# A change to a kernel

A Trainium2 kernel in raw Bass for eight cores. Each change is traced through the code before it is run; then its result is given, and at the end why.

## The inputs

From the reference program:

~~~python
D_MODEL = 2048
BATCH = 1
SEQ = 128
DEPTH = 1
DEC_BATCH = 1
DEC_SEQ = 512
PAST_LEN = 128
GRID_W = 64
D_A = 1024
H_B = 32
HEAD_DIM = 64
D_B = H_B * HEAD_DIM
LORA_W = 96
LORA_A = 96
LORA_G = 256
N_DIR = 2
PEER_HEADS = 8
N_KEYS = 128
N_EXPERTS = N_KEYS * N_KEYS
D_KEY = 256
HALF_KEY = D_KEY // 2
PEER_TOPK = 16
TOKEN_BLOCK = 128
RMS_EPS = 1e-6
GN_EPS = 64e-5
IN_WIDTHS = (D_A, D_A, D_A, D_B, D_B, D_B, LORA_W, LORA_W, LORA_A, LORA_A, LORA_G, D_MODEL, D_MODEL)
D_IN = 3 * D_A + 3 * D_B + 2 * LORA_W + 2 * LORA_A + LORA_G + 2 * D_MODEL
kernel_name = "hybrid_conv_rwkv7_peer_prefix_dit"
_drawn_inputs = setup_inputs
def setup_inputs(seed: int = 0) -> dict:
    key = jax.random.key(seed)
    ks = iter(jax.random.split(key, 32))
    nrm = lambda shape, s: jax.random.normal(next(ks), shape, jnp.float32) * s
    L = DEPTH
    return {
        "x_prompt": nrm((BATCH, SEQ, D_MODEL), 1.0),
        "x_sample": nrm((DEC_BATCH, DEC_SEQ, D_MODEL), 1.0),
        "state_rwkv": nrm((DEC_BATCH, L, N_DIR, H_B, HEAD_DIM, HEAD_DIM), 0.5),
        "c": nrm((DEC_BATCH, D_MODEL), 1.0),
        "c_ctx": nrm((D_MODEL,), 1.0),
        "w_ada": nrm((L, D_MODEL, 6 * D_MODEL), 0.5 * D_MODEL ** -0.5),
        "b_ada": nrm((L, 6 * D_MODEL), 0.01),
        "norm1_g": 1.0 + nrm((L, D_MODEL), 0.1),
        "norm2_g": 1.0 + nrm((L, D_MODEL), 0.1),
        "w_in": nrm((L, D_MODEL, D_IN), D_MODEL ** -0.5),
        "conv_w": nrm((L, 3, D_A), 0.5),
        "w_out_a": nrm((L, D_A, D_MODEL), D_A ** -0.5),
        "w0": nrm((L, N_DIR, D_B), 1.0),
        "w_up": nrm((L, N_DIR, LORA_W, D_B), 0.5 * LORA_W ** -0.5),
        "a0": nrm((L, N_DIR, D_B), 0.1),
        "a_up": nrm((L, N_DIR, LORA_A, D_B), 0.5 * LORA_A ** -0.5),
        "g_up": nrm((L, LORA_G, D_B), LORA_G ** -0.5),
        "k_k": 0.85 + nrm((L, D_B), 0.05),
        "k_a": 1.0 + nrm((L, D_B), 0.05),
        "r_k": nrm((L, H_B, HEAD_DIM), 0.1),
        "ln_g": 1.0 + nrm((L, D_B), 0.1),
        "ln_b": nrm((L, D_B), 0.01),
        "w_o": nrm((L, D_B, D_MODEL), D_B ** -0.5),
        "w_mix": nrm((L, D_MODEL, D_MODEL), D_MODEL ** -0.5),
        "w_q": nrm((L, D_MODEL, PEER_HEADS * D_KEY), D_MODEL ** -0.5),
        "sub_keys": nrm((L, 2, PEER_HEADS, N_KEYS, HALF_KEY), HALF_KEY ** -0.5),
        "u_tab": nrm((L, N_EXPERTS, D_MODEL), D_MODEL ** -0.5),
        "v_tab": nrm((L, N_EXPERTS, D_MODEL), 0.5),
        "final_g": 1.0 + nrm((D_MODEL,), 0.1),
    }
def setup_inputs(seed=0):
    import zlib
    import numpy as np
    out = dict(_drawn_inputs(seed))
    spreads = {}
    factors = {'state_rwkv': 8.0, 'b_ada': 2.871, 'k_k': 26.677, 'ln_g': 4.888, 'ln_b': 47.477}
    for name, (base, spread) in spreads.items():
        noise = np.random.default_rng([zlib.crc32(name.encode()), seed]).standard_normal(out[name].shape)
        drawn = base * np.exp(spread * noise) if base else spread * noise
        out[name] = __import__('jax').numpy.asarray(drawn.astype(out[name].dtype))
    for name, factor in factors.items():
        out[name] = (out[name] * factor).astype(out[name].dtype)
    return out
~~~

## The kernel

This version passes the check below. Parts that the changes do not touch are left out, as marked.

~~~python
from contextlib import ExitStack
import numpy as np
import concourse.bass as bass
from concourse import mybir
F32 = mybir.dt.float32
F32R = mybir.dt.float32r
U32 = mybir.dt.uint32
ALU = mybir.AluOpType
ACT = mybir.ActivationFunctionType
AX = mybir.AxisListType
P = 128
N_CORES = 8
# ... lines 13 to 20 left out
HEAD = 64
# ... lines 22 to 25 left out
TOPK = 16
# ... lines 27 to 45 left out
UNITS = 2 * PAIRS
N_GROUPS = NJ // PAIRS
# ... lines 48 to 50 left out
class WeightStream:
    def __init__(self, nc, ctx, name, dram):
# ... lines 53 to 59 left out
        self.used = nc.alloc_semaphore(name + "_used")
# ... lines 61 to 64 left out
    def split_hi(self, act, r, slot):
# ... lines 66 to 68 left out
        act.activation(self.hi[:, slot, :], self.raw[:, slot, :], ACT.Copy).then_inc(self.hi_done, 1)
# ... lines 70 to 73 left out
    def products(self, pe, r, slot, out, x_hi, x_lo, columns):
        pe.wait_ge(self.lo_done, 2 * r + slot + 1)
        for k in range(UK):
            w_hi = self.hi[:, slot, k * P:(k + 1) * P]
            w_lo = self.lo[:, slot, k * P:(k + 1) * P]
            for n, (w, x) in enumerate(((w_hi, x_hi), (w_hi, x_lo), (w_lo, x_hi))):
                for bank, t0, t1 in columns:
                    last = pe.matmul(out[:, bank, 0:t1 - t0], w, x[:, slot * UK + k, t0:t1],
# ... lines 82 to 84 left out
def mod_tile(dve, m, tile, cond_rows, mod, prod, done, count):
    for g in range(2):
        if count + g:
            dve.wait_ge(done, count + g)
        dve.tensor_tensor_reduce(prod, tile, cond_rows[:, g, :], 1.0, 0.0, ALU.mult, ALU.add, mod[:, m, g:g + 1]
                                 ).then_inc(done, 1)
def modulation(nc, io, mod, cond_rows):
# ... lines 92 to 96 left out
    with ExitStack() as ctx:
        sb = lambda name, *shape: ctx.enter_context(nc.sbuf_tensor("m_" + name, [P, *shape], F32))
        sem = lambda name: nc.alloc_semaphore("m_" + name)
# ... lines 100 to 107 left out
        cond_done, part_done, copied, turned, mod_done, tile_done = (
            sem("cond_done"), sem("part"), sem("copied"), sem("turned"), sem("done"), sem("tile"))
# ... lines 110 to 127 left out
        def _(act):
# ... lines 129 to 131 left out
            for i in range(N):
# ... lines 133 to 135 left out
                act.activation(sums[:, i % 2, :], ps[:, i % 2, :], ACT.Copy).then_inc(copied, 1)
        @block.vector
        def _(dve):
# ... lines 139 to 156 left out
            dve.tensor_tensor(early, early, bias[:, 0:MOD_EARLY, None].to_broadcast((P, MOD_EARLY, 2)), ALU.add)
# ... lines 158 to 181 left out
def norm(nc, io, name, x, gain, scale, shift, out_hi, out_lo, x_dram):
    with ExitStack() as ctx:
        sb = lambda n, *shape: ctx.enter_context(nc.sbuf_tensor(name + n, [P, *shape], F32))
        sem = lambda n: nc.alloc_semaphore(name + n)
# ... lines 186 to 201 left out
        def _(act):
# ... lines 203 to 211 left out
            for k in range(KT):
                act.wait_ge(shifted, len(GROUPS) * (k + 1))
                act.activation(out_hi[:, k, :], out[:, k % 2, :], ACT.Copy).then_inc(hi_done, 1)
# ... lines 215 to 228 left out
        def _(dve):
            dve.wait_ge(loaded, 48)
            dve.tensor_scalar(amp[:], scale, 1.0, None, ALU.add).then_inc(amp_done, 1)
# ... lines 232 to 237 left out
            for k in range(KT):
# ... lines 239 to 242 left out
                for col, t0, t1 in GROUPS:
                    dve.tensor_scalar(out[:, k % 2, t0:t1], out[:, k % 2, t0:t1], amp[:, k, col:col + 1],
                                      shift[:, k, col:col + 1], ALU.mult, ALU.add).then_inc(shifted, 1)
# ... lines 246 to 250 left out
def in_scan_order(kind):
    bank, first, end = kind[-1]
# ... lines 253 to 255 left out
    return ((None, None, slice(0, n)), (bank, backward(x1, x1 + GRID_W), slice(n, n + GRID_W)),
            (bank, backward(own, own + OWN_S), slice(n + GRID_W, n + N_OWN)))
def project(nc, io, name, dram, tiles, x_hi, x_lo, late=None):
    with ExitStack() as ctx:
        sem = lambda n: nc.alloc_semaphore(name + n)
# ... lines 261 to 295 left out
        def _(act):
            for slot in range(2):
                ws.split_hi(act, 0, slot)
            for r in range(N):
# ... lines 300 to 307 left out
                for bank, src, dst in in_scan_order(columns):
                    if bank is None and len(columns) == 2:
                        last = act.activation(halves(out[:, s, dst]), ps[:, s, :, 0:HALF], func)
                    elif bank is None:
                        last = act.activation(out[:, s, dst], ps[:, s, 0, dst], func)
                    else:
                        last = act.activation(out[:, s, dst], ps[:, s, bank, src], func)
# ... lines 315 to 320 left out
        def _(dve):
# ... lines 322 to 331 left out
            if late:
# ... lines 333 to 335 left out
                dve.tensor_tensor(rest, rest, bias[:, MOD_EARLY:, None].to_broadcast((P, N_LATE, 2)), ALU.add)
TOK = 64
NS, NCH = 6, 12
CH_X0, CH_X1, CH_OWN_A, CH_Y, CH_OWN_B = range(7, 12)
STEPS_IN_CHAIN = 7
# ... lines 341 to 348 stand in the diff
OUT_STACKS = (4, 5)
WITH_READ = ((CH_X1, 0), (CH_OWN_A, 1), (CH_OWN_B, 2))
PREP_PE = ("w0", "w1", "a0", "a1", "sq0", "sq1", "cum00", "cum01", "cum10", "cum11")
PREP_ACT = ("square0", "square1", "sg0", "sg1", "aa0", "aa1", "log0", "log1", "root0", "root1",
# ... lines 353 to 359 stand in the diff
    return c // 2 - OUT_STACKS[0]
def state_of(c):
    return c if c < STEPS_IN_CHAIN else STEPS_IN_CHAIN
def rwkv(nc, io, s_stored):
    W = UNITS * HEAD
    with ExitStack() as ctx:
        def sb(name, *shape, dt=F32):
            return ctx.enter_context(nc.sbuf_tensor("r_" + name, [P, *shape], dt))
        sem = lambda name: nc.alloc_semaphore("r_" + name)
        masks, causal = sb("masks", LEVELS_DONE + 1, TOK), sb("causal", 2, TOK)
        ident, eye64 = sb("ident", P), sb("eye64", TOK)
        lm, head_ones, par = sb("lm", 2 * TOK), sb("head_ones", P), sb("par", NJ, 4)
# ... lines 372 to 376 left out
        aa, em, e_l, e_h = sb("aa", PAIRS, NV), sb("em", PAIRS, NCH, 2, TOK), sb("e_l", PAIRS, N_OUT), sb("e_h", 2, PAIRS, NCH)
        sg = sb("sg", NS, W)
        root = lambda p: em[:, p].rearrange("p c m t -> p (c m t)")[:, 0:NV]
        a_t, b_t, k_t = sb("a_t", PAIRS, NV), sb("b_t", PAIRS, NV), sb("k_t", PAIRS, NV)
        r_t, rkd = sb("r_t", 2, PAIRS, N_OUT), sb("rkd", PAIRS, N_OUT)
# ... lines 382 to 388 stand in the diff
        s_hat, z, s_a = sb("s_hat", 2, PAIRS, HEAD), sb("z", PAIRS, HEAD), sb("s_a", PAIRS, HEAD)
        from_b, s_out = sb("from_b", 4, PAIRS, HEAD), sb("s_out", PAIRS, HEAD)
        hop, c_q, c_stay = sb("hop", PAIRS, N_SUMS), sb("c_q", PAIRS, N_SUMS), sb("c_stay", PAIRS, 4)
        c_a, c_b = sb("c_a", PAIRS, 4), sb("c_b", PAIRS, 4)
        picked = sb("picked", 2, PAIRS, 2, NO)
        bank = ctx.enter_context(nc.psum_tensor("r_bank", [P, 6, 512], F32))
# ... lines 395 to 401 left out
        ml_done, xt_part, xt_ready, x_ready = sem("ml"), sem("xt_part"), sem("xt"), sem("x")
        mx_out, mx_in, add_out = sem("mx_out"), sem("mx_in"), sem("add_out")
# ... lines 404 to 411 left out
        after = lambda names, i, name: len(names) * i + names.index(name) + 1
# ... lines 413 to 417 left out
        half = lambda f: slice(f * TOK, (f + 1) * TOK)
        cols = lambda c: slice(c * TOK, (c + 1) * TOK)
        out_cols = lambda c: slice((c - CH_X1) * TOK, (c - CH_X1 + 1) * TOK)
# ... lines 421 to 423 left out
        PH = ((0, 0), (0, 1), (1, 0), (1, 1))
        HALF_V = NV // 2
        aux_low = aux[:, :, 0:HALF_V]
        pq_first = lambda s: 4 if s % 2 == 0 else 2
# ... lines 428 to 438 stand in the diff
                if i >= 2:
                    pe.wait_ge(sel_in, i - 1)
                if i:
                    wait_act(pe, i - 1, "em11")
            else:
                wait_act(pe, i, "sg0")
            for s in W_STACKS[n]:
                place = aux[:, s % 4 // 2, (s % 2) * W:(s % 2 + 1) * W].rearrange("p (a n) -> p a n", a=PAIRS)
# ... lines 447 to 476 left out
        def turn_pe(pe, i, s):
# ... lines 478 to 484 left out
            for k, src in enumerate((b_t, k_t, kv, a_t)):
                if s >= PQ_STACKS and k < K_V:
                    continue
                for p in range(PAIRS):
                    of = src[:, p, 1, s * P:(s + 1) * P] if k == K_V else src[:, p, s * P:(s + 1) * P]
                    last = pe.transpose(bank[:, k // 2, (k % 2) * W + p * P:(k % 2) * W + (p + 1) * P], of, ident[:])
            last.then_inc(t_out, 1)
        def products_pe(pe, i, s):
# ... lines 493 to 500 left out
            for p in range(PAIRS):
                for h in range(2):
                    for c in chunks_of(s):
                        f = c % 2
                        pe.matmul(bank[half(f), 2 + h, p * TOK:(p + 1) * TOK], k_t[half(h), p, cols(c)], a_t[half(h), p, cols(c)],
                                  start=True, stop=True)
            for n, left in enumerate((b_t, k_t)):
                for p in range(PAIRS):
                    for h in range(2):
                        for c in chunks_of(s) if s in OUT_STACKS else ():
                            f, t0 = c % 2, (1 + n) * P + p * TOK
                            pe.matmul(bank[half(f), 2 + h, t0:t0 + TOK], left[half(h), p, cols(c)],
                                      r_t[half(h), i % 2, p, out_cols(c)], start=True, stop=True)
            for p in range(PAIRS):
                for h in range(2):
                    for c in chunks_of(s):
                        last = pe.matmul(bank[half(c % 2), 4 + h, p * TOK:(p + 1) * TOK], b_t[half(h), p, cols(c)], a_t[half(h), p, cols(c)],
                                         start=True, stop=True)
            last.then_inc(b_out, 1)
        def first_w_pe(pe, i, n):
# ... lines 521 to 526 left out
            for s in (2 * n, 2 * n + 1):
                for p, h in PH:
                    for c in chunks_of(s):
                        f, at = c % 2, (s % 2) * W + unit(p, h).start
                        last = pe.matmul(bank[half(f), 4 + n % 2, at:at + HEAD], ka[half(f), s, q_of(p, h), :],
                                         tok[half(f), s, K_V, unit(p, h)], start=True, stop=True)
            last.then_inc(w_out, 1)
        def bonus_pe(pe, i):
            pe.wait_ge(w_in, N_W * (i + 1))
            for p in range(PAIRS):
                for slot in range(2):
                    at = slot * UNITS + 2 * p
                    last = pe.matmul(bank[:, 4, at:at + 2], rkd[:, p, slot * P:(slot + 1) * P], head_ones[:, 0:P:HEAD],
                                     start=True, stop=True)
            last.then_inc(bonus_out, 1)
# ... lines 542 to 578 stand in the diff
                pe.wait_ge(g_in, NS * i + s - 1)
            for p, h in PH:
                for c in chunks_of(s):
                    f = c % 2
                    place = bank[half(f), s % 2, :].rearrange("p (k n) -> p k n", k=2)[:, :, unit(p, h)]
                    last = pe.matmul(place, xt[half(f), s, q_of(p, h), :], tok[half(f), s, K_A:K_W + 1, unit(p, h)],
                                     start=True, stop=True)
            last.then_inc(g_out, 1)
# ... lines 587 to 598 stand in the diff
            tk = lambda f, k, p, h: tok[half(f), s, k, unit(p, h)]
            with_state = lambda f: 2 * s + f < STEPS_IN_CHAIN or 2 * s + f == CH_X1
            with_sum = lambda f: 2 * s + f <= CH_X1
            for p in range(PAIRS) if s < PQ_STACKS else ():
                for f, h in ((0, 0), (1, 1), (0, 1), (1, 0)):
# ... lines 604 to 613 left out
            for c, n in WITH_READ:
                if c // 2 == s:
                    f = c % 2
                    for p, h in PH:
                        place = (aux[half(h), 1, n * P + p * TOK:n * P + (p + 1) * TOK] if f else
                                 pq_bank(s, 1)[half(h), p * TOK:(p + 1) * TOK])
# ... lines 620 to 643 left out
        def outputs_pe(pe, i):
# ... lines 645 to 649 left out
            for p in range(PAIRS):
                for c, n in WITH_READ:
                    for h in range(2):
                        at = slot_of(c) * P + p * HEAD
                        last = pe.matmul(O_BANKS[h][half(c % 2), at:at + HEAD], read_t[half(h), n, p, :], state[c](h, p),
# ... lines 655 to 665 left out
        def prepare_act(act, k, i):
# ... lines 667 to 690 left out
            if k >= 6:
# ... lines 692 to 695 left out
                flat = em[:, p].rearrange("p c m t -> p c (m t)")
                if n == 0:
                    act.activation(by_half(flat[:, 0:8]), aux[:].rearrange("p a (s t) -> p a s t", t=P), ACT.Exp, scale=DECAY_RATE
                                   ).then_inc(prep_act, 1)
                else:
                    four = aux[:, :, 0:2 * P].rearrange("p a (s t) -> p a s t", t=P)
                    act.activation(by_half(flat[:, 8:12]), four, ACT.Exp, scale=DECAY_RATE)
                    act.activation(e_l[:, p].rearrange("p (s a t) -> p a s t", a=2, t=TOK), four[:, :, :, 0:TOK],
# ... lines 704 to 709 left out
        def turn_act(act, i, s):
            act.wait_ge(t_out, NS * i + s + 1)
            if s < PQ_STACKS:
                act.activation(tok[:, s, K_B:K_W].rearrange("p k n -> p (k n)"), bank[:, 0:2].rearrange("p a n -> p (a n)"), ACT.Copy
                               ).then_inc(tok_in, 1)
            else:
                act.activation(tok[:, s, K_V:K_W].rearrange("p k n -> p (k n)"), bank[:, 1], ACT.Copy).then_inc(tok_in, 1)
            act.wait_ge(b_out, NS * i + s + 1)
            act.activation(m[:, s].rearrange("p (h a) t -> p h (a t)", a=2), bank[:, 4:6, 0:P], ACT.Copy).then_inc(m_in, 1)
        def first_w_act(act, i, n):
            act.wait_ge(w_out, N_W * i + n + 1)
            act.activation(tok[:, 2 * n:2 * n + 2, K_W, :], bank[:, 4 + n % 2].rearrange("p (s n) -> p s n", s=2), ACT.Copy
# ... lines 722 to 737 stand in the diff
                act.activation(tok[:, s, K_A:K_W + 1].rearrange("p k n -> p (k n)"), bank[:, s % 2], ACT.Copy).then_inc(g_in, 1)
            for slot in range(2):
                act.wait_ge(ro_out, 2 * i + 1 + slot)
                act.activation(o_tok[:, slot], (pq_bank(OUT_STACKS[1], 1) if slot else aux[:, 0])[:, 0:W], ACT.Copy).then_inc(o_in, 1)
        def select_act(act, i):
# ... lines 743 to 745 left out
            act.activation(picked[:, i % 2], SEL_BANK.rearrange("p (a s t) -> p a s t", a=PAIRS, s=2)[:, :, :, 0:NO],
                           ACT.Copy).then_inc(sel_in, 1)
        def prepare_dve(dve, k, i):
# ... lines 749 to 755 left out
            if k in (7, 9):
                p = (k - 7) // 2
                chunks = lambda t: t.rearrange("p (c t) -> p c t", t=TOK)
# ... lines 759 to 763 left out
        def finish_prepare_dve(dve, i):
            step = lambda instruction: instruction.then_inc(prep_dve, 1)
            chunks = lambda t: t.rearrange("p (c t) -> p c t", t=TOK)
            for p in range(PAIRS):
                wait_pool(dve, i, f"kd{p}")
                step(dve.tensor_tensor(chunks(k_t[:, p]), chunks(aa[:, p]), em[:, p, :, 0, :], ALU.mult))
                step(dve.scalar_tensor_tensor(rkd[:, p], r_in[:, p], param(PAIRS * i + p, 3), aa[:, p, CH_X1 * TOK:],
                                              ALU.mult, ALU.mult))
            step(dve.reciprocal(e_h[:, i % 2], em[:, :, :, 0, TOK - 1]))
        def products_dve(dve, i, s):
            dve.wait_ge(b_out, NS * i + s + 1)
            first = dve.tensor_tensor(ka[:, s].rearrange("p (h a) t -> p h a t", a=2),
                                      bank[:, 2:4, 0:P].rearrange("p h (a t) -> p h a t", a=2),
                                      causal[:, 0, None, None, :].to_broadcast((P, 2, PAIRS, TOK)), ALU.mult)
# ... lines 778 to 780 left out
            dve.tensor_tensor(brkr[:, s - OUT_STACKS[0]].rearrange("p h k a t -> p h (k a) t"),
                              bank[:, 2:4, P:3 * P].rearrange("p h (k t) -> p h k t", t=TOK),
                              causal[:, 1, None, None, :].to_broadcast((P, 2, 2 * PAIRS, TOK)), ALU.mult).then_inc(set_in, 1)
        def bonus_dve(dve, i):
            dve.wait_ge(bonus_out, i + 1)
            by = lambda t: t.rearrange("p o (u v) -> p o u v", v=HEAD)
            scale = bank[:, 4, 0:2 * UNITS].rearrange("p (o u) -> p o u", u=UNITS)[:, :, :, None]
            dve.tensor_tensor(by(bonus[:]), by(tok[:, OUT_STACKS[0]:, K_V, :]), scale.to_broadcast((P, 2, UNITS, HEAD)), ALU.mult
                              ).then_inc(bonus_in, 1)
        def first_inverse_dve(dve, i, b):
            stacks, at = BATCHES[b], batch_stacks(b)
# ... lines 792 to 815 stand in the diff
            c, n = 2 * s, 2 if 2 * s + 1 < STEPS_IN_CHAIN else 1
            dve.tensor_tensor(pt[:, state_of(c):state_of(c) + n], by(pq_pair(s)[:, 0:n, 0:P]),
                              eye64[:, None, None, :].to_broadcast((P, n, PAIRS, HEAD)), ALU.add).then_inc(pt_in, 1)
            n = 2 if c + 1 < N_SUMS else 1
            if s == 0:
# ... lines 821 to 824 left out
        def finish_carry_dve(dve, i):
# ... lines 826 to 831 left out
            r_of = r_t[:, i % 2].rearrange("p a (n t) -> p n a t", t=TOK)
            dve.tensor_tensor(read_t[:, 0], pq_bank(OUT_STACKS[0], 1)[:, 0:P].rearrange("p (a t) -> p a t", a=PAIRS),
                              r_of[:, 0], ALU.add)
            dve.tensor_tensor(read_t[:, 1:3], aux[:, 1, P:3 * P].rearrange("p (n a t) -> p n a t", a=PAIRS, t=TOK),
                              r_of[:, 1:4:2], ALU.add).then_inc(read_in, 1)
        def chain_dve(dve, i, c):
            now, to = CHAIN_BANK[:, 0:P].rearrange("p (a v) -> p a v", a=PAIRS), (c + 1) % 2
            dve.wait_ge(step_out, STEPS_IN_CHAIN * i + c + 1)
            if c % 2:
                for p in range(PAIRS):
                    last = dve.scalar_tensor_tensor(s_hat[:, to, p, :], now[:, p], hop[:, p, c:c + 1], qs[:, c, p, :], ALU.mult, ALU.add)
# ... lines 843 to 849 left out
            dve.tensor_tensor(z[:], now, qs[:, c], ALU.add).then_inc(z_done, 1)
# ... lines 851 to 857 left out
            for p in range(PAIRS):
                last = dve.scalar_tensor_tensor(s_hat[:, to, p, :], z[:, p, :], c_stay[:, p, n:n + 1], from_b[:, n, p, :], ALU.mult, ALU.add)
            last.then_inc(step_in, 1)
            for p in range(PAIRS):
                if n:
                    last = dve.scalar_tensor_tensor(s_a[:, p, :], z[:, p, :], c_a[:, p, n:n + 1], s_a[:, p, :], ALU.mult, ALU.add)
# ... lines 864 to 866 left out
            if c == 0:
                dve.wait_ge(final_part, i + 1)
                dve.tensor_tensor(s_out[:], s_out[:], qs[:, CH_X1], ALU.add).then_inc(s_final, 1)
        def outputs_dve(dve, i):
# ... lines 871 to 874 left out
            for h in range(2):
                out = by_pair(o_tok[half(1)])[:, :, :, h, :]
                dve.tensor_tensor(out, out, place(h, half(1)), ALU.add)
                out = by_pair(o_tok[half(0)])[:, 0, :, h, :]
                last = dve.tensor_tensor(out, out, place(h, half(0))[:, 0], ALU.add)
            last.then_inc(o_added, 1)
        def inverse_pool(pool, i, prep):
            for level in range(1, LEVELS_DONE + 1):
                for b, stacks in enumerate(BATCHES):
# ... lines 884 to 890 stand in the diff
                if level == 2:
                    coefficients_pool(pool, i)
                if level in (4, 5):
                    prep(level - 4)
# ... lines 895 to 931 left out
        def _(pe):
# ... lines 933 to 942 left out
            for i in range(N_GROUPS):
                more = i + 1 < N_GROUPS
                inverse_pe(pe, i, lambda n: PREP_STEPS[PREP_AT[n]](pe, i + 1) if more and n in PREP_AT else None)
# ... lines 946 to 950 left out
                for s in range(STEPS_IN_CHAIN):
                    chain_pe(pe, i, s)
                    if more and s < NS:
                        turn_pe(pe, i + 1, s)
                        products_pe(pe, i + 1, s)
                    elif more:
                        first_w_pe(pe, i + 1, 0)
                outputs_pe(pe, i)
                if more:
# ... lines 960 to 962 left out
                if more:
                    bonus_pe(pe, i + 1)
        @block.scalar
        def _(act):
# ... lines 967 to 974 left out
            for i in range(N_GROUPS):
                more = i + 1 < N_GROUPS
                inverse_act(act, i, lambda n: prepare_act(act, PREP_AT[n], i + 1) if more and n in PREP_AT else None)
                solve_act(act, i)
                if more:
# ... lines 980 to 985 left out
        def _(dve):
# ... lines 987 to 993 left out
            dve.tensor_scalar(par[:, :, 2:3], par[:, :, 1:2], -1.0, 1.0, ALU.mult, ALU.add).then_inc(ready, 1)
            dve.memset(eps[:], KK_EPS).then_inc(ready, 1)
            dve.memset(c_q[:], 1.0).then_inc(ready, 1)
            dve.tensor_scalar(lm[:, 0:TOK], causal[:, 1], -0.5, None, ALU.add).then_inc(ready, 1)
            dve.tensor_scalar(lm[:, TOK:], causal[:, 0], -1.0, 0.5, ALU.mult, ALU.add).then_inc(ready, 1)
            dve.wait_ge(ready, READY)
            for k in range(len(PREP_STEPS)):
                prepare_dve(dve, k, 0)
# ... lines 1002 to 1008 stand in the diff
                more = i + 1 < N_GROUPS
                inverse_dve(dve, i, lambda n: prepare_dve(dve, PREP_AT[n], i + 1) if more and n in PREP_AT else None)
                for s in range(PQ_STACKS):
                    carry_dve(dve, i, s)
                    if s == 2 and more:
                        dve.wait_ge(bonus_out, i + 1)
                        finish_prepare_dve(dve, i + 1)
                finish_carry_dve(dve, i)
                for s in range(STEPS_IN_CHAIN):
                    chain_dve(dve, i, s)
# ... lines 1019 to 1025 stand in the diff
        @block.gpsimd
        def _(pool):
            pool.wait_ge(const_loaded, 16 * CONSTS)
            pool.wait_ge(ready, READY)
            for k in range(2):
# ... lines 1031 to 1034 left out
        def _(sync):
# ... lines 1036 to 1044 left out
            for f in range(2):
                const(causal[half(f)], io["r_causal"][0:TOK, :, 0:TOK])
                const(eye64[half(f)], io["ident"][0:TOK, 0:TOK])
                const(masks[half(f)], io["r_masks"][0:TOK, 0:LEVELS_DONE + 1, 0:TOK])
# ... lines 1049 to 1087 left out
def finish_rwkv(nc, io, gd, y):
    PIECES = ((0, 6), (6, 12), (12, 16))
    with ExitStack() as ctx:
        sb = lambda s, *shape: ctx.enter_context(nc.sbuf_tensor("f_" + s, [P, *shape], F32))
        sem = lambda s: nc.alloc_semaphore("f_" + s)
# ... lines 1093 to 1139 left out
        def _(dve):
# ... lines 1141 to 1146 left out
            for n, (other, op) in enumerate(((root[:], ALU.mult), (gain[:, :, None].to_broadcast((P, NJ, NO)), ALU.mult),
                              (shift[:, :, None].to_broadcast((P, NJ, NO)), ALU.add), (bonus, ALU.add))):
# ... lines 1149 to 1153 left out
class WeightRing:
    SLOTS = 4
    def __init__(self, nc, ctx, dram):
# ... lines 1157 to 1159 left out
        self.used = nc.alloc_semaphore("own_w_used")
# ... lines 1161 to 1172 left out
    def product(self, pe, r, out, x, n, first=0, tiles=KT):
# ... lines 1174 to 1179 left out
def norm_own(nc, io, name, x, n, groups, gain, scale, shift, out, x_dram=None, out_dram=None, stored=None, ws=None):
    QUARTERS, KQ = 4, KT // 4
    with ExitStack() as ctx:
        sb = lambda s, *shape: ctx.enter_context(nc.sbuf_tensor(name + s, [P, *shape], F32))
        sem = lambda s: nc.alloc_semaphore(name + s)
# ... lines 1185 to 1225 left out
        def _(dve):
            dve.wait_ge(loaded, 48)
            if scale is not None:
                dve.tensor_scalar(amp[:], scale, 1.0, None, ALU.add).then_inc(amp_done, 1)
# ... lines 1230 to 1247 left out
            for i, (col, t0, t1) in enumerate(groups):
                dve.wait_ge(step, 2 + i)
                dve.tensor_tensor(out[:, :, t0:t1], out[:, :, t0:t1],
                                  shift[:, :, col:col + 1].to_broadcast((P, KT, t1 - t0)), ALU.add).then_inc(step, 1)
def conv_own(nc, io, ws, h, z_out):
    with ExitStack() as ctx:
        sb = lambda s, *shape: ctx.enter_context(nc.sbuf_tensor("a_" + s, [P, *shape], F32))
        sem = lambda s: nc.alloc_semaphore("a_" + s)
# ... lines 1256 to 1284 left out
        def _(pe):
            for j in range(ZT):
                for s in range(3):
# ... lines 1288 to 1290 left out
                    ws.product(pe, 3 * j + s, ps[:, j % 2, s, 0:n], h, n).then_inc(ws.used, 1)
        @block.scalar
        def _(act):
            for j in range(ZT):
# ... lines 1295 to 1297 left out
                act.activation(c[:, j % 2, 0:width(j)], ps[:, j % 2, 0, 0:width(j)], ACT.Copy).then_inc(c_copied, 1)
        @block.vector
        def _(dve):
            dve.wait_ge(consts_loaded, 32)
            for j in range(ZT):
# ... lines 1303 to 1312 left out
                for i, (tap, t, src, count) in enumerate(taps_of(j)):
                    dve.wait_ge(conv_done, STEPS * j + 1 + i)
                    dve.scalar_tensor_tensor(out[:, t:t + count], zj[:, src:src + count], taps[:, j, tap:tap + 1],
                                             out[:, t:t + count], ALU.mult, ALU.add).then_inc(conv_done, 1)
# ... lines 1317 to 1319 left out
def gates_own(nc, io, ws, h, z, gated_a, gate_b, gd):
    UNITS = 5
    with ExitStack() as ctx:
        sem = lambda s: nc.alloc_semaphore("g_" + s)
# ... lines 1324 to 1332 left out
        def _(pe):
            for i in range(KT // 2):
# ... lines 1335 to 1339 left out
                for s in range(2):
                    if i:
                        pe.wait_ge(sig_done, 4 * (i - 1) + 2 * (s + 1))
                    for e in (1, 2):
                        ws.product(pe, UNITS * i + 2 * s + e, ps[:, s, e, 0:WIDE], h, WIDE).then_inc(ws.used, 1)
            pe.wait_ge(sig_done, 2 * KT)
            for e in range(2):
                ws.product(pe, UNITS * KT // 2 + e, ps[:, e, 1, 0:WIDE], h, WIDE).then_inc(ws.used, 1)
        @block.scalar
        def _(act):
            for n in range(KT):
                i, s = divmod(n, 2)
                ws.wait_used(act, UNITS * i + 2 * s + 3)
# ... lines 1353 to 1356 left out
            for e in range(2):
                ws.wait_used(act, UNITS * KT // 2 + e + 1)
# ... lines 1359 to 1365 left out
def merge_own(nc, io, ws, y, gated_a, gate_b, merged):
    with ExitStack() as ctx:
        sem = lambda s: nc.alloc_semaphore("mg_" + s)
# ... lines 1369 to 1379 left out
        def _(pe):
            for n in range(KT):
                if n >= 2:
                    pe.wait_ge(gated, n - 1)
                ws.product(pe, n, ps[:, n % 2, 0:WIDE], y, WIDE).then_inc(ws.used, 1)
        @block.vector
        def _(dve):
            for n in range(KT):
# ... lines 1388 to 1390 left out
                dve.tensor_tensor(merged[:, n, 0:NO], merged[:, n, 0:NO], gated_a[:, n, :], ALU.add).then_inc(summed, 1)
def mix_own(nc, io, ws, merged, gate1, x1):
    with ExitStack() as ctx:
        sem = lambda s: nc.alloc_semaphore("mx_" + s)
# ... lines 1395 to 1403 left out
        def _(pe):
            for n in range(KT):
                if n >= 2:
                    pe.wait_ge(added, 2 * (n - 1))
                ws.product(pe, n, ps[:, n % 2, 0:WIDE], merged, WIDE).then_inc(ws.used, 1)
        @block.vector
        def _(dve):
            dve.wait_ge(x_loaded, 16)
            for n in range(KT):
                ws.wait_used(dve, n + 1)
                for col, t0, t1 in OWN_GROUPS:
                    dve.scalar_tensor_tensor(x1[:, n, t0:t1], ps[:, n % 2, t0:t1], gate1[:, n, col:col + 1],
                                             x1[:, n, t0:t1], ALU.mult, ALU.add).then_inc(added, 1)
def top_experts(nc, io, ws, h2, picks):
    H = PEER_HEADS
    LOWEST = -3.4e38
    NB = 1
    with ExitStack() as ctx:
        tok = lambda n, *shape, dt=F32: ctx.enter_context(nc.sbuf_tensor("t_" + n, [NO, *shape], dt))
        sem = lambda n: nc.alloc_semaphore("t_" + n)
# ... lines 1424 to 1449 left out
        def _(pe):
# ... lines 1451 to 1458 left out
            for r in range(2 * H):
                if r >= 2:
                    pe.wait_ge(q_copied, r - 1)
                ws.product(pe, r, q_ps[:, r % 2, 0:WIDE], h2, WIDE).then_inc(ws.used, 1)
# ... lines 1463 to 1469 left out
        def _(act):
            for r in range(2 * H):
# ... lines 1472 to 1475 left out
                act.activation(q[:, half, :], q_ps[:, half, 0:NO], ACT.Copy).then_inc(q_copied, 1)
# ... lines 1477 to 1479 left out
                act.activation(scores[:, half, 0], s_ps[0:NO, half, 0:N_KEYS], ACT.Copy).then_inc(s_copied, 1)
# ... lines 1481 to 1484 left out
        def _(dve):
            STEPS = 20
            def body(i):
                done, used = [0], [0]
# ... lines 1489 to 1492 left out
                def after_steps():
                    wait_apart(step, STEPS * i + done[0])
# ... lines 1495 to 1525 left out
                dve.wait_ge(step, STEPS * i + done[0])
# ... lines 1527 to 1531 left out
                dve.wait_ge(step, STEPS * i + done[0])
                dve.tensor_copy(top[:], cand[:, :, 0:TOPK]).then_inc(shifted, 1)
                finish(dve.tensor_copy(ab_f[:], ab[:]))
                dve.wait_ge(step, STEPS * i + done[0])
                flat = (NO, NB * TOPK, TOPK)
# ... lines 1537 to 1541 left out
                dve.wait_ge(step, STEPS * i + done[0])
# ... lines 1543 to 1546 left out
                dve.wait_ge(step, STEPS * i + done[0])
# ... lines 1548 to 1551 left out
                dve.wait_ge(step, STEPS * i + done[0])
                finish(dve.reciprocal(total[:], total[:]))
                dve.wait_ge(step, STEPS * i + done[0])
                finish(dve.tensor_tensor(res[:, 2], res[:, 2], total[:, :, None].to_broadcast((NO, NB, TOPK)), ALU.mult))
                dve.wait_ge(step, STEPS * i + done[0])
# ... lines 1557 to 1561 left out
def experts_own(nc, io, h2, picks, x1, gate2):
    SLOTS = 4
    HALF_D = D // 2
    with ExitStack() as ctx:
        sb = lambda s, *shape, dt=F32: ctx.enter_context(nc.sbuf_tensor("e_" + s, [P, *shape], dt))
        sem = lambda s: nc.alloc_semaphore("e_" + s)
# ... lines 1568 to 1653 left out
        def _(act):
            act.wait_ge(turned, 1)
            act.activation(weights[:], o_ps[:, 1, 0:NO], ACT.Copy).then_inc(weights_ready, 1)
            act.wait_ge(h_turned, 1)
            for half in range(2):
                act.activation(h_hi[:, half * HALF_D:(half + 1) * HALF_D], h_ps[:, half, :], ACT.Copy).then_inc(hi_done, 1)
# ... lines 1660 to 1664 left out
            for c in range(4):
                act.activation(out_rows[:, c * 512:(c + 1) * 512], o_ps[0:NO, c, :], ACT.Copy).then_inc(out_copied, 1)
        @block.vector
        def _(dve):
            flat = lambda n: picks[:, n].rearrange("p h k -> p (h k)")
            dve.tensor_scalar(ids_f[:], flat(0), float(N_KEYS), None, ALU.mult).then_inc(ids_done, 1)
            dve.wait_ge(ids_done, 1)
            dve.tensor_tensor(ids_f[:], ids_f[:], flat(1), ALU.add).then_inc(ids_done, 1)
# ... lines 1673 to 1691 left out
            for t in range(NO):
                dve.wait_ge(u_loaded[t % SLOTS], 16 * (t // SLOTS + 1))
                for half in range(2):
# ... lines 1695 to 1697 left out
                    dve.tensor_tensor_reduce(prod[:], u[:, t % SLOTS, half * HALF_D:(half + 1) * HALF_D], h_ps[:, half, :],
                                             1.0, 0.0, ALU.mult, ALU.add, score[:, t, half:half + 1]).then_inc(scored, 1)
# ... lines 1700 to 1710 left out
            dve.tensor_tensor(x1, x1, out[:], ALU.add).then_inc(added, 1)
# ... lines 1712 to 1714 left out
def program(nc, io):
    y_stored, state_stored = nc.alloc_semaphore("y_stored"), nc.alloc_semaphore("state_stored")
    with ExitStack() as outer:
# ... lines 1718 to 1748 left out
        with (nc.sbuf_tensor("h2", [P, KT, WIDE], F32) as h2,
              nc.sbuf_tensor("picks", [NO, 3, PEER_HEADS, TOPK], F32) as picks):
# ... lines 1751 to 1769 left out
    before, after = max(p - 1, 0), min(p + OWN_P, T_PROMPT - 1)
# ... lines 1771 to 1773 left out
    first, last = float(core > 0), float(core < N_CORES - 1)
# ... lines 1775 to 1797 left out
def layout(x_prompt, x_sample, state_rwkv, c, c_ctx, w_ada, b_ada, norm1_g, norm2_g, w_in, conv_w,
# ... lines 1799 to 1825 left out
    level = lambda l: (i[:, None] >> (l + 1) == i >> (l + 1)) & (i[:, None] >> l & 1 == 0) & (i >> l & 1 == 1)
# ... lines 1827 to 1864 left out
~~~

## The check

Each version is built for the chip and then run in the instruction-level simulator with its race detector on. The run must end, and the outputs must be finite and agree with the reference within bounds. A version can fail by a data race, a semaphore race, a deadlock, NaN or inf, wrong values, a read of memory that it has not written, or a refusal by the build. The simulator fills memory that was never written with NaN and refuses most reads of bytes that still belong to an earlier tile.

## Change 1, to the kernel above

~~~diff
--- before.py
+++ after.py
@@ -341,8 +341,8 @@
 N_STATES, N_SUMS = 8, 9
 K_B, K_K, K_V, K_A, K_W = range(5)
 W_STACKS = ((0, 1, 2, 3), (4, 5))
-BATCHES = ((0, 1, 2), (3, 4, 5))
-BATCH = len(BATCHES[0])
+BATCHES = ((0, 1), (2, 3), (4, 5))
+NB, BATCH = len(BATCHES), len(BATCHES[0])
 PQ_STACKS = 5
 N_W = NS // 2
 LEVELS_DONE = 5
@@ -353,7 +353,7 @@
             "em00", "em01", "em10", "em11", "rate0", "rate1")
 PREP_DVE = ("kk0", "kk1", "a_t0", "b_t0", "r_t0", "a_t1", "b_t1", "r_t1", "k_t0", "rkd0", "k_t1", "rkd1", "e_h")
 PREP_POOL = ("aa_kk0", "aa_kk1", "kd0", "kd1")
-PREP_AT = {0: 0, 2: 1, 4: 2, 6: 3, 8: 4, 9: 5, 11: 6, 12: 7, 13: 8, 15: 9}
+PREP_AT = {0: 0, 3: 1, 6: 2, 9: 3, 12: 4, 14: 5, 17: 6, 18: 7, 20: 8, 23: 9}
 def chunks_of(s):
     return 2 * s, 2 * s + 1
 def slot_of(c):
@@ -382,7 +382,7 @@
         tok = sb("tok", NS, 5, W)
         ka, m = sb("ka", NS, UNITS, TOK), sb("m", NS, UNITS, TOK)
         brkr = sb("brkr", 2, 2, 2, PAIRS, TOK)
-        m_l = sb("m_l", 2, BATCH, UNITS, TOK)
+        m_l = sb("m_l", NB, BATCH, UNITS, TOK)
         x, xt, t_sb = sb("x", NS, UNITS, TOK), sb("xt", NS, UNITS, TOK), sb("t_sb", NS, UNITS, TOK)
         pt, qs = sb("pt", N_STATES, PAIRS, HEAD), sb("qs", N_SUMS, PAIRS, HEAD)
         read_t, o_tok, bonus = sb("read_t", len(WITH_READ), PAIRS, TOK), sb("o_tok", 2, W), sb("bonus", 2, W)
@@ -428,11 +428,8 @@
         pq_bank = lambda s, f: bank[:, pq_first(s) + f]
         pq_pair = lambda s: bank[:, pq_first(s):pq_first(s) + 2]
         batch_stacks = lambda b: slice(BATCHES[b][0], BATCHES[b][-1] + 1)
-        def pair_of(level, product, b):
-            n = (4 * (level - 1) + 2 * product + b) % 3
-            return bank[:, 2 * n:2 * n + 2].rearrange("p a n -> p (a n)")
-        def in_pair(level, product, b):
-            return pair_of(level, product, b)[:, 0:BATCH * W]
+        def bank_of(product, b):
+            return bank[:, NB * product + b]
         def decay_low_pe(pe, i, n):
             if n == 0:
                 pe.wait_ge(k_loaded, 16 * 3 * PAIRS * (i + 1))
@@ -542,37 +539,37 @@
         def inverse_pe(pe, i, prep):
             for level in range(1, LEVELS_DONE + 1):
                 for b, stacks in enumerate(BATCHES):
-                    done = 2 * (level - 1) + b
-                    pe.wait_ge(x_ready, 10 * i + done + 1)
-                    pe.wait_ge(ml_done, 10 * i + done + 1)
+                    done = NB * (level - 1) + b
+                    pe.wait_ge(x_ready, NB * LEVELS_DONE * i + done + 1)
+                    pe.wait_ge(ml_done, NB * LEVELS_DONE * i + done + 1)
                     if level == 1:
                         pe.wait_ge(tok_in if b == 0 else set_in, NS * (i + 1))
                     for s in stacks:
                         for q in range(UNITS):
                             for f in range(2):
                                 at = ((s % BATCH) * UNITS + q) * TOK
-                                last = pe.matmul(pair_of(level, 0, b)[half(f), at:at + TOK], m_l[half(f), b, s % BATCH, q, :],
+                                last = pe.matmul(bank_of(0, b)[half(f), at:at + TOK], m_l[half(f), b, s % BATCH, q, :],
                                                  x[half(f), s, q, :], start=True, stop=True)
                     last.then_inc(mx_out, 1)
-                    prep(4 * (level - 1) + b)
+                    prep(2 * NB * (level - 1) + b)
                 for b, stacks in enumerate(BATCHES):
-                    done = 2 * (level - 1) + b
+                    done = NB * (level - 1) + b
                     if level == 1 and b == 0:
                         pe.wait_ge(bonus_in, i + 1)
                         pe.wait_ge(w_in, N_W * (i + 1))
-                    pe.wait_ge(mx_in, 10 * i + done + 1)
+                    pe.wait_ge(mx_in, NB * LEVELS_DONE * i + done + 1)
                     for s in stacks:
                         for q in range(UNITS):
                             for f in range(2):
                                 at = ((s % BATCH) * UNITS + q) * TOK
-                                last = pe.matmul(pair_of(level, 1, b)[half(f), at:at + TOK], t_sb[half(f), s, q, :], xt[half(f), s, q, :],
+                                last = pe.matmul(bank_of(1, b)[half(f), at:at + TOK], t_sb[half(f), s, q, :], xt[half(f), s, q, :],
                                                  start=True, stop=True)
                     last.then_inc(add_out, 1)
-                    prep(4 * (level - 1) + 2 + b)
+                    prep(2 * NB * (level - 1) + NB + b)
         def solve_pe(pe, i, s):
             b = s // BATCH
             if s % BATCH == 0:
-                pe.wait_ge(xt_ready, 12 * i + 11 + b)
+                pe.wait_ge(xt_ready, NB * (LEVELS_DONE + 1) * i + NB * LEVELS_DONE + b + 1)
             if s < 2:
                 pe.wait_ge(w_in, N_W * (i + 1))
             else:
@@ -587,12 +584,11 @@
         def carry_pe(pe, i, s):
             pe.wait_ge(g_in, NS * i + s + 1)
             if s == 0:
+                pe.wait_ge(xt_ready, NB * (LEVELS_DONE + 1) * (i + 1))
                 if i + 1 < N_GROUPS:
                     wait_act(pe, i + 1, "em11")
                 elif i:
                     pe.wait_ge(sel_in, i)
-            if s == 1:
-                pe.wait_ge(xt_ready, 12 * i + 12)
             if s >= 2:
                 pe.wait_ge(pt_in, PQ_STACKS * i + s - 1)
                 pe.wait_ge(q_in, PQ_STACKS * i + s - 1)
@@ -722,16 +718,16 @@
                            ).then_inc(w_in, 1)
         def inverse_act(act, i, prep):
             for level in range(1, LEVELS_DONE + 1):
-                for b in range(2):
-                    done = 2 * (level - 1) + b
-                    act.wait_ge(mx_out, 10 * i + done + 1)
+                for b in range(NB):
+                    done = NB * (level - 1) + b
+                    act.wait_ge(mx_out, NB * LEVELS_DONE * i + done + 1)
                     if level > 1:
-                        act.wait_ge(add_out, 10 * i + done - 1)
-                    act.activation(t_sb[:, batch_stacks(b)].rearrange("p s q t -> p (s q t)"), in_pair(level, 0, b), ACT.Copy
+                        act.wait_ge(add_out, NB * LEVELS_DONE * i + done + 1 - NB)
+                    act.activation(t_sb[:, batch_stacks(b)].rearrange("p s q t -> p (s q t)"), bank_of(0, b), ACT.Copy
                                    ).then_inc(mx_in, 1)
-                    prep(4 * (level - 1) + b)
-                for b in range(2):
-                    prep(4 * (level - 1) + 2 + b)
+                    prep(2 * NB * (level - 1) + b)
+                for b in range(NB):
+                    prep(2 * NB * (level - 1) + NB + b)
         def solve_act(act, i):
             for s in range(NS):
                 act.wait_ge(g_out, NS * i + s + 1)
@@ -792,24 +788,24 @@
             shape = (P, len(stacks), UNITS, TOK)
             dve.wait_ge(m_in, NS * i + stacks[-1] + 1)
             dve.tensor_tensor(xt[:, at], m[:, at], masks[:, 0, None, None, :].to_broadcast(shape), ALU.mult).then_inc(xt_part, 1)
-            dve.wait_ge(xt_part, 2 * i + b + 1)
+            dve.wait_ge(xt_part, NB * i + b + 1)
             dve.tensor_tensor(xt[:, at], xt[:, at], eye64[:, None, None, :].to_broadcast(shape), ALU.add).then_inc(xt_ready, 1)
-            dve.wait_ge(xt_ready, 12 * i + b + 1)
+            dve.wait_ge(xt_ready, NB * (LEVELS_DONE + 1) * i + b + 1)
             flat = lambda t: t[:, at].rearrange("p s q t -> p (s q t)")
             dve.transpose(flat(x), flat(xt)).then_inc(x_ready, 1)
         def inverse_dve(dve, i, prep):
             for level in range(1, LEVELS_DONE + 1):
-                for b in range(2):
-                    prep(4 * (level - 1) + b)
-                for b in range(2):
+                for b in range(NB):
+                    prep(2 * NB * (level - 1) + b)
+                for b in range(NB):
                     done, at = 2 * (level - 1) + b, batch_stacks(b)
                     flat = lambda t: t[:, at].rearrange("p s q t -> p (s q t)")
-                    dve.wait_ge(add_out, 10 * i + done + 1)
-                    dve.tensor_tensor(flat(xt), flat(xt), in_pair(level, 1, b), ALU.add).then_inc(xt_ready, 1)
+                    dve.wait_ge(add_out, NB * LEVELS_DONE * i + done + 1)
+                    dve.tensor_tensor(flat(xt), flat(xt), bank_of(1, b), ALU.add).then_inc(xt_ready, 1)
                     if level < LEVELS_DONE:
-                        dve.wait_ge(xt_ready, 12 * i + 2 + done + 1)
+                        dve.wait_ge(xt_ready, NB * (LEVELS_DONE + 1) * i + NB + done + 1)
                         dve.transpose(flat(x), flat(xt)).then_inc(x_ready, 1)
-                    prep(4 * (level - 1) + 2 + b)
+                    prep(2 * NB * (level - 1) + NB + b)
         def carry_dve(dve, i, s):
             dve.wait_ge(pq_out, PQ_STACKS * i + s + 1)
             by = lambda t: t.rearrange("p f (a v) -> p f a v", a=PAIRS)
@@ -884,7 +880,7 @@
                     if level == 1:
                         pool.wait_ge(m_in, NS * i + stacks[-1] + 1)
                     else:
-                        pool.wait_ge(mx_out, 10 * i + 2 * (level - 2) + b + 1)
+                        pool.wait_ge(mx_out, NB * LEVELS_DONE * i + NB * (level - 2) + b + 1)
                     n = len(stacks)
                     pool.tensor_tensor(m_l[:, b, 0:n], m[:, batch_stacks(b)],
                                        masks[:, level, None, None, :].to_broadcast((P, n, UNITS, TOK)), ALU.mult).then_inc(ml_done, 1)
@@ -1002,7 +998,7 @@
             finish_prepare_dve(dve, 0)
             for s in range(NS):
                 products_dve(dve, 0, s)
-            for b in range(2):
+            for b in range(NB):
                 first_inverse_dve(dve, 0, b)
             bonus_dve(dve, 0)
             for i in range(N_GROUPS):
@@ -1019,7 +1015,7 @@
                     if more and s < NS:
                         products_dve(dve, i + 1, s)
                 outputs_dve(dve, i)
-                for b in range(2) if more else ():
+                for b in range(NB) if more else ():
                     first_inverse_dve(dve, i + 1, b)
                 if more:
                     bonus_dve(dve, i + 1)
~~~

### Trace

1. Hunks, in order.
 - Constants: `BATCHES` becomes three pairs of stacks, so `NB, BATCH` = 3, 2 (before: two batches of three).
 - `PREP_AT`: ten prepare steps move to slots 0 to 23 of a new range of 30.
 - `m_l` becomes `(NB, BATCH, UNITS, TOK)`.
 - `pair_of`/`in_pair` give way to `bank_of(product, b)`, one PSUM bank each.
 - `inverse_pe`: counts of `x_ready`, `ml_done`, `mx_in`; output banks; prep slots.
 - `solve_pe`: the `xt_ready` count.
 - `carry_pe`: the `xt_ready` wait moves from `s == 1` to `s == 0`.
 - `inverse_act`: loops over NB; counts of `mx_out` and `add_out`; source bank.
 - `first_inverse_dve`: counts of `xt_part`, `xt_ready`.
 - `inverse_dve`: loops over NB; counts of `add_out`, `xt_ready`; source bank.
 - `inverse_pool`: the `mx_out` count.
 - The two callers loop over `range(NB)`.

2. Shapes and banks. `prepare_act` and the `ka` rearranges use PAIRS as 2, so UNITS = 4 and W = 256. A batch has 2 stacks * 4 units * 64 = 512 fp32 columns, exactly one 2 KiB bank. `at` runs from 0 to (1*4+3)*64 = 448, and 448+64 = 512. `bank_of` gives 3*product+b, that is 0 to 5, inside `[P, 6, 512]`. `m_l` held 2*3 and holds 3*2 stack blocks, so no space is added. `s % BATCH` is 0, 1 for (0,1), (2,3) and (4,5), as wanted. These fit.

3. Semaphore totals for one group. `x_ready`: 3 from `first_inverse_dve`, 3 at each of levels 1 to 4, so 15 = NB*LEVELS_DONE. `xt_ready`: 3 first, then 15, so 18 = NB*(LEVELS_DONE+1). `mx_out`, `mx_in`, `add_out` and `ml_done`: 15 each. `xt_part`: 3. The multipliers of i agree everywhere.

4. Are the first PSUM writes of the inverse guarded? Level 1, b=0 writes bank 0 after `tok_in`; for b=1, 2 `set_in` at NS*(i+1) covers the products banks 2 and 3. The second product waits on `bonus_in` and `w_in` at b=0, before banks 3, 4 and 5 are written, covering the bonus and first-w reads of banks 4 and 5. The `m_in` reads of banks 4 and 5 precede `x_ready`, since `first_inverse_dve` waits for them. This closes.

5. `inverse_pe` and `inverse_act`. At level 2, b=0, `done` = 3: PE waits `x_ready` >= 4, the first level-1 transpose, right. ACT waits `mx_out` >= 4 and `add_out` >= 3+1-3 = 1, so level 1's read of `t_sb` for batch 0 has ended. At level 5, b=2, `done` = 14: `mx_out` >= 15 and `add_out` >= 12. The second product waits `mx_in` >= done+1, which also orders ACT's reads. The Pool wait at level 2, b=0 is `mx_out` >= 1, freeing `m_l[0]`. All right.

6. `solve_pe`: b=0 waits 18i+16, the first level-5 add; b=2 waits 18i+18. `carry_pe` s=0 takes banks 4 and 5, and the wait for 18(i+1) now stands before it, which would cover DVE's reads of banks 3 to 5. This move closes so long as the adds themselves are ordered.

7. `inverse_dve`. The unchanged context line reads `done, at = 2 * (level - 1) + b, batch_stacks(b)`. The other engines use `NB * (level - 1) + b`. Does the factor 2 matter with b in 0, 1, 2? Level 1: `done` = 0, 1, 2, and the waits `add_out` >= 1, 2, 3 are right. Level 2: `done` = 2, 3, 4, waits 3, 4, 5, whereas the increments for level 2 are numbers 4, 5, 6. Level 5: `done` = 8, 9, 10, waits 9, 10, 11, whereas numbers 13, 14, 15 are meant.

8. Level 2, b=0, group 0. DVE met `add_out` >= 3 at level 1, b=2. The same wait passes at once, and `dve.tensor_tensor(flat(xt), flat(xt), bank_of(1, b), ALU.add)` reads bank 3 and rewrites `xt` for stacks 0 and 1. PE's level-2 second product writes that same bank 3 and reads that same `xt` as the moving operand, after waiting only on `mx_in` >= 4. That wait is met by ACT copying the level-2 first product, which needs `x_ready` >= 4, a level-1 transpose. Does anything else order DVE's add against these PE matmuls? PE waits on no `xt_ready` inside the inverse, and the `prep` call for slot 6 belongs to the next group's preparation and supplies no `add_out` 4. Nothing printed orders them.

9. The following transpose. `dve.wait_ge(xt_ready, 18*i + 3 + done + 1)` at level 2, b=0 gives 6. The first pass gave 3 increments and level 1 gave 3 more, so 6 is already the count that includes level 1, b=2; the add just issued is number 7. The transpose can therefore read `xt` without a wait on the add before it. The Trainium skill's VectorE page says the per-op DRAIN does not make a same-engine read after write safe. The same transpose rewrites `x` for stacks 0 and 1 while PE's level-2 first product may be reading it.

10. Could the weak waits hang instead? Every one is lower than the true count, and the totals of increments are unchanged, so no wait is starved by them. Each semaphore has one incrementing engine, so a semaphore race is not the natural form. The sums would also be wrong, since bank 3 would contribute level 1's product twice.

11. Forecast. Batch counts, banks and the other engines' waits line up; the one stale factor in `inverse_dve` leaves level 2 onward unordered on every schedule: DVE against PE on bank 3, on `xt` and on `x`, and DVE's transpose against its own add. The Trainium skill's PSUM page makes the bank access by two engines a collision as well. The race detector should report this in group 0, before any output can be compared, so wrong values rank second.

Verdict before the run: it fails with a data race (chance of passing: 3 in 100).

### Result

The version failed with a data race.

~~~text
RaceCondition: Single-core race (core 0)
READ(r_xt) without proper synchronization with prior op WRITE(r_xt) which is DVE instruction #578, but this READ is only synchronized with DVE instructions through #576.
Prior Instruction I-16829 : DVE TensorTensor wait:S[r_add_out]>=3 out=[dt.float32@r_xt_set:[[1536, 128], [1, 512]]] in=[dt.float32@r_xt_set:[[1536, 128], [1, 512]], dt.float32@r_bank_set+1536:[[3072, 128], [1, 512]]] op=AluOpType.add  update:S[r_xt]++1
Current Instruction I-16831 : DVE StreamTranspose wait:S[r_xt]>=6 out=[dt.float32@r_x_set:[[1536, 128], [1, 512]]] in=[dt.float32@r_xt_set:[[1536, 128], [1, 512]]]  update:S[r_x]++1
~~~

## Trying a fix

Step 9 found this fault, with step 7's stale `done = 2 * (level - 1) + b`: at level 2, b=0 it gives 2, hence the message's `add_out` >= 3 on the add and `xt` >= 6 on the transpose, where 4 and 7 are due. The factor must be NB.

~~~diff
--- before.py
+++ after.py
@@ -799,5 +799,5 @@
                     prep(2 * NB * (level - 1) + b)
                 for b in range(NB):
-                    done, at = 2 * (level - 1) + b, batch_stacks(b)
+                    done, at = NB * (level - 1) + b, batch_stacks(b)
                     flat = lambda t: t[:, at].rearrange("p s q t -> p (s q t)")
                     dve.wait_ge(add_out, NB * LEVELS_DONE * i + done + 1)
~~~

With NB, level 2, b=0 waits for `add_out` >= 4 and `xt_ready` >= 7; level 5, b=2 waits for 15, the group's total, so no count is unreachable. Each add then follows its own matmuls and each transpose its own add. The other printed counts already use NB. What remains is a second fault in the moved prepare steps or in left-out lines that kept counts of two batches, hidden so far by this early race. Chance of passing: 82 in 100.

The patched version passed the check.

The pass confirms that the one changed factor cures the fault in the simulator; the patched version was not run on a chip. It adds no order beyond what each add and transpose needs, and it gives up nothing of the change: three batches and the one-bank outputs stay. The second fault that the forecast allowed for in the moved prepare steps or left-out lines did not show. The printed lines show no other stale factor.

## Why change 1 failed

A VectorE instruction that reads what the one before it wrote needs a semaphore wait that covers that write, directly or through another engine that waited for it, or an explicit drain between the two: the Trainium skill's VectorE page says the per-op DRAIN does not make it safe. With two batches the factor 2 was the batch count, which protected these lines. On a chip (not run) the early add may also use a stale bank 3 while TensorE writes it, a collision by the PSUM page.

The trace in hindsight. The forecast was right. Step 7 decided it by finding the stale factor, and step 9 named the reported pair exactly.

One clause goes too far. Step 10 says "bank 3 would contribute level 1's product twice"; the weak wait only permits that, if DVE reads before TensorE rewrites the bank, and no run shows it.

The DVE against PE races of steps 8 and 9 follow from the printed waits but are not in the message; the waits of the prepare steps are left out and could order part of them. The patched line removes them too, as the add then waits for its own product. The pass of the patched version settles, for the simulator, the banks and counts in steps 2 to 6.

To carry over. When a change alters how many batches a loop makes, recompute on every engine the running index that feeds its waits, including lines the diff leaves as context. Run the second level by hand, since level 1 hides a wrong stride.
